# A change to a kernel

A Trainium2 kernel in Tile for eight cores. Each change is traced through the code before it is run; then its result is given, and at the end why.

## The inputs

From the reference program:

~~~python
D_MODEL = 2048
BATCH = 1
SEQ = 256
DEPTH = 2
CHUNK = 64
HEAD_DIM = 64
ROPE_THETA = 10000.0
EPS = 1e-6
NEG_INF = -1e30
A_HEADS = 8
A_BACK = 8
REL_CLIP = 128
A_WIDTH = A_HEADS * HEAD_DIM
B_HEADS = 16
B_KV_HEADS = 2
B_GROUP = B_HEADS // B_KV_HEADS
WINDOW = 128
B_BACK = WINDOW // CHUNK - 1
B_WIDTH = B_HEADS * HEAD_DIM
B_KV_WIDTH = B_KV_HEADS * HEAD_DIM
C_HEADS = 4
C_DIM = HEAD_DIM
C_VDIM = 2 * HEAD_DIM
C_WIDTH = C_HEADS * C_VDIM
Q_BLOCK = 128
MIX_WIDTH = A_WIDTH + B_WIDTH + C_WIDTH
IN_COLS = [A_WIDTH, A_WIDTH, A_WIDTH, B_WIDTH, B_KV_WIDTH, B_KV_WIDTH, C_WIDTH, C_WIDTH, C_WIDTH]
IN_WIDTH = sum(IN_COLS)
D_FF = 4 * D_MODEL
kernel_name = "hybrid_chunk_streaming_encoder"
_drawn_inputs = setup_float32
def setup_float32(seed: int = 0) -> dict:
    key = jax.random.key(0)
    ks = jax.random.split(key, 20)
    f32 = jnp.float32
    def nrm(k, shape, scale):
        return jax.random.normal(k, shape, f32) * scale
    def gain(k, shape):
        return 1.0 + 0.02 * jax.random.normal(k, shape, f32)
    L = DEPTH
    return {
        "x": jax.random.normal(ks[0], (BATCH, SEQ, D_MODEL), f32),
        "norm1_g": gain(ks[1], (L, D_MODEL)),
        "w_in": nrm(ks[2], (L, D_MODEL, IN_WIDTH), D_MODEL ** -0.5),
        "a_qnorm_g": gain(ks[3], (L, HEAD_DIM)),
        "a_knorm_g": gain(ks[4], (L, HEAD_DIM)),
        "a_rel_bias": nrm(ks[5], (L, A_HEADS, 2 * REL_CLIP + 1), 0.1),
        "b_qnorm_g": gain(ks[6], (L, HEAD_DIM)),
        "b_knorm_g": gain(ks[7], (L, HEAD_DIM)),
        "b_sinks": nrm(ks[8], (L, B_HEADS), 0.5),
        "c_qnorm_g": gain(ks[9], (L, C_DIM)),
        "c_knorm_g": gain(ks[10], (L, C_DIM)),
        "c_lambda_q1": nrm(ks[11], (L, C_DIM), 0.1),
        "c_lambda_k1": nrm(ks[12], (L, C_DIM), 0.1),
        "c_lambda_q2": nrm(ks[13], (L, C_DIM), 0.1),
        "c_lambda_k2": nrm(ks[14], (L, C_DIM), 0.1),
        "c_subln_g": gain(ks[15], (L, C_VDIM)),
        "w_out": nrm(ks[16], (L, MIX_WIDTH, D_MODEL), MIX_WIDTH ** -0.5),
        "norm2_g": gain(ks[17], (L, D_MODEL)),
        "w_up": nrm(ks[18], (L, D_MODEL, D_FF), D_MODEL ** -0.5),
        "w_down": nrm(ks[19], (L, D_FF, D_MODEL), D_FF ** -0.5),
    }
def setup_float32(seed=0):
    import zlib
    import numpy as np
    out = dict(_drawn_inputs(seed))
    spreads = {}
    factors = {'norm1_g': 3.223,
     'a_qnorm_g': 8.0,
     'a_knorm_g': 8.0,
     'a_rel_bias': 6.883,
     'b_qnorm_g': 8.0,
     'b_knorm_g': 8.0,
     'b_sinks': 8.0,
     'c_qnorm_g': 5.85,
     'c_knorm_g': 5.398,
     'c_lambda_q1': 4.092,
     'c_lambda_q2': 3.028,
     'c_lambda_k2': 2.67,
     'c_subln_g': 6.217}
    for name, (base, spread) in spreads.items():
        noise = np.random.default_rng([zlib.crc32(name.encode()), seed]).standard_normal(out[name].shape)
        drawn = base * np.exp(spread * noise) if base else spread * noise
        out[name] = __import__('jax').numpy.asarray(drawn.astype(out[name].dtype))
    for name, factor in factors.items():
        out[name] = (out[name] * factor).astype(out[name].dtype)
    return out
def setup_inputs():
    return {k: jnp.asarray(v).astype(jnp.bfloat16) for k, v in setup_float32(0).items()}
~~~

## The kernel

This version passes the check below. Lines that stand in the diff are not repeated here, as marked.

~~~python
import functools
import math
from contextlib import ExitStack
import ml_dtypes
import numpy as np
from concourse import bass, mybir
from concourse.libnrt import (
    PhysicalAddress,
    get_dma_mask_from_physical,
    logical_to_physical_core_id,
)
F32 = mybir.dt.float32
BF = mybir.dt.bfloat16
FH = mybir.dt.float16
ALU = mybir.AluOpType
ACTF = mybir.ActivationFunctionType
AX = mybir.AxisListType
POOL = mybir.EngineType.Pool
EIGHT = ("core_a", "core_b", "hbm")
EPS = 1e-6
D = 2048
def input_shard_spec():
    return {
        "w_out": (None, None, EIGHT),
        "w_up": (None, None, EIGHT),
        "w_down": (None, EIGHT, None),
        "norm2_g": (None, EIGHT),
        "a_rel_bias": (None, EIGHT, None),
        "b_sinks": (None, EIGHT),
    }
@functools.cache
def _peers(parity, phys, logical):
    base = logical - logical % 8
    pds = [logical_to_physical_core_id(base + r, parity, trn_type="TRN2") for r in range(8)]
    masks = [get_dma_mask_from_physical(phys, pd) for pd in pds]
    taken = 0
    out = [None] * 8
    for r in sorted(range(8), key=lambda r: bin(masks[r]).count("1")):
        es = [e for e in range(16) if (masks[r] & ~taken) >> e & 1][:2]
        assert len(es) == 2
        em = sum(1 << e for e in es)
        taken |= em
        pa = PhysicalAddress.from_phys(pds[r])
        out[r] = (pa.rid, pa.pnc, em)
    return out
def kernel(tc, ins, outs):
    nc = tc.nc
    pe, dve, act, pool, sp = nc.tensor, nc.vector, nc.scalar, nc.gpsimd, nc.sync
    x_d, out_d = ins["x"][0], outs[0][0]
    stack = ExitStack()
    with stack:
        P1 = stack.enter_context(tc.sbuf_pool(name="p1", bufs=1))
        PW = stack.enter_context(tc.sbuf_pool(name="pw", bufs=1))
        PT = stack.enter_context(tc.sbuf_pool(name="pt", bufs=2))
        PS = stack.enter_context(tc.psum_pool(name="ps", bufs=1))
        def t1(shape, dt, name):
            return P1.tile(shape, dt, name=name)
        def tt(shape, dt, tag, bufs=2):
            return PT.tile(shape, dt, name=tag, tag=tag, bufs=bufs)
        def acc(shape, dt=F32):
            return PS.tile(shape, dt, name="acc", tag="acc", bufs=4)
        def att(shape, dt=F32):
            return PS.tile(shape, dt, name="att", tag="att", bufs=4)
        pid = sp.partition_id()
        eye = np.eye(128, dtype=np.float32)
        cst = np.zeros((3, 128, 128), np.float32)
# ... lines 67 to 76 stand in the diff
        sn = np.sin(ang)
        sn[:, :32] *= -1.0
        cs_d = nc.inline_tensor(np.stack([np.cos(ang), sn], 1).astype(np.float32), name="ropecs")
        ropecs = t1([128, 2, 2, 64], F32, "ropecs_sb")
        NEG = -8e30
        mk = np.zeros((128, 3, 256), np.float32)
        mk[:64, 0, 64:128] = NEG
        mk[:64, 1, 192:] = NEG
        mk[:64, 1, :64] = NEG
        mk[64:, 1, :128] = NEG
        mk[:64, 2, 192:] = NEG
        mk_d = nc.inline_tensor(mk.astype(ml_dtypes.bfloat16), name="masks")
        mk_sb = t1([128, 3, 256], BF, "mk_sb")
        fac_d = nc.inline_tensor(
# ... lines 91 to 150 stand in the diff
        with nc.allow_non_contiguous_dma("tiny per-partition gains"):
            act.dma_start(out=g2c[:], in_=ins["norm2_g"][:, :].rearrange("l (m p) -> p l m", p=128))
            act.dma_start(out=gsub[:], in_=ins["c_subln_g"][:, :].rearrange("l p -> p l"))
            sp.dma_start(out=g1own[:], in_=ins["norm1_g"][1, bass.ds(pid * 256, 256)].rearrange("(m p) -> p m", p=128))
        ident = cst_sb[:, 0, :]
        antid = cst_sb[:, 1, :]
        ones = cst_sb[:, 2, :]
        onesf = t1([128, 128], F32, "onesf")
        pool.memset(onesf[:], 1.0)
        nhalf = t1([128, 8], F32, "nhalf")
        pool.memset(nhalf[:], -0.5)
        m128 = t1([128, 128], FH, "m128")
        pool.memset(m128[:], 1.0 / 128.0)
        g2f = t1([128, 2, 2], F32, "g2f")
        pool.tensor_copy(g2f[:], g2c[:])
        g1f = t1([128, 2], F32, "g1f")
        pool.tensor_copy(g1f[:], g1own[:])
        gsubf = t1([128, 2], F32, "gsubf")
        lam_init = [0.8 - 0.6 * math.exp(-0.3 * l) for l in range(2)]
        for l in range(2):
            pool.tensor_scalar(gsubf[:, l:l + 1], gsub[:, l:l + 1], 128.0 * (1.0 - lam_init[l]), None, ALU.mult)
        order = [0, 2, 2, 4, 1, 3, 5]
        def rope_tab(l, h):
            ct = tt([128, 7, 64], F32, "ctab", 2)
            st = tt([128, 7, 64], F32, "stab", 2)
            pool.memset(st[:, 0:5:4, :], 0.0)
            for i, g in enumerate(order):
                if g < 2:
                    pool.tensor_copy(ct[:, i, :], gq[:, l, g, :])
                else:
                    pool.tensor_tensor(ct[:, i, :], gq[:, l, g, :], ropecs[:, h, 0, :], ALU.mult)
                    pool.tensor_tensor(st[:, i, 0:32], gq[:, l, g, 32:64], ropecs[:, h, 1, 0:32], ALU.mult)
                    pool.tensor_tensor(st[:, i, 32:64], gq[:, l, g, 0:32], ropecs[:, h, 1, 32:64], ALU.mult)
            return ct, st
        lprod = tt([128, 2, 2, 64], F32, "rl")
        lsum = t1([128, 2, 2], F32, "lsum")
        lfac = t1([128, 2], F32, "lfac")
        for j in range(2):
            dve.tensor_tensor(lprod[:, j], lamv[:, 2 * j], lamv[:, 2 * j + 1], ALU.mult)
        dve.tensor_reduce(lsum[:], lprod[:], AX.X, ALU.add)
        act.activation(lsum[:], lsum[:], ACTF.Exp)
        dve.tensor_tensor(lfac[:], lsum[:, 0], lsum[:, 1], ALU.subtract)
        for l in range(2):
            dve.tensor_scalar(lfac[:, l:l + 1], lfac[:, l:l + 1], lam_init[l], fac_sb[:, 1:2], ALU.add, ALU.mult)
        dve.tensor_scalar(lfac[:], lfac[:], fac_sb[:, 0:1], None, ALU.add)
        nsink = t1([128, 2, 4], F32, "nsink")
        pool.memset(nsink[:], 1e30)
        pool.tensor_scalar(nsink[:, :, 1:3], sink[:], -1.0, None, ALU.mult)
        rev = t1([1, 2, 384], BF, "rev")
        for l in range(2):
            dve.tensor_scalar(rev[:, l, 0:128], biasrow[:, l, 256:257].to_broadcast([1, 128]), 8.0, None, ALU.mult)
            dve.tensor_scalar(rev[:, l, 127:383], biasrow[:, l, 256:0:-1], 8.0, None, ALU.mult)
            dve.memset(rev[:, l, 383:384], 0.0)
        rev_d = nc.dram_tensor("rev_scratch", [2, 384], BF)
        act.dma_start(out=rev_d[:, :].unsqueeze(0), in_=rev[:])
        bias_sb = t1([128, 2, 256], BF, "bias_sb")
        for l in range(2):
# ... lines 208 to 239 stand in the diff
        dve.tensor_copy(g1c[:], g1ps[:])
        rtok0 = []
        for h in range(2):
            for q in range(4):
                ps = acc([128, 4, 128], BF)
                for j in range(4):
# ... lines 246 to 257 stand in the diff
            rtok0.append(ss)
        for h in range(2):
            ps = acc([128, 2, 128], BF)
            for m in range(2):
                pe.transpose(ps[:, m, :], x_own_tok[:, h, 128 * m:128 * m + 128], ident)
            act.copy(x_own[h][:], ps[:])
# ... lines 264 to 277 stand in the diff
            else:
                st = att([128, 1])
                pe.matmul(st[:], lhsT=ss8[0][h][:], rhs=onesf[:8, 0:1], start=True, stop=True)
                dve.tensor_scalar(msq[:], st[:], 1.0 / D, EPS, ALU.mult, ALU.add)
            v = tt([128, 256], FH, f"v{h}", 1)
            VV[h] = v
# ... lines 284 to 289 stand in the diff
            dve.tensor_scalar(me_[:], msq[:], EPS, None, ALU.mult)
            dve.tensor_scalar(s7[:], s7[:], 1.0 / 64, me_[:], ALU.mult, ALU.add)
            pool.tensor_tensor(s7[:], s7[:], nhalf[:, 0:7], ALU.pow)
# ... lines 293 to 306 stand in the diff
            dve.tensor_tensor(hl[:, 0:4, 1, :], a[:, 0:4], hl[:, 0:4, 0, :], ALU.subtract)
            act.copy(hl[:, 4:7, 1, :], a[:, 4:7])
# ... lines 309 to 318 stand in the diff
            dve.tensor_copy(kT[:], tp[:, 4:7, :])
            act.copy(qT[:], tp[:, 0:4, :])
            act.copy(k2T[:], tp2[:])
            KT[h] = (kT, k2T)
            return qT
        def stage_attn(l, h, qT):
            nk = h + 1
            K = 128 * nk
            kmap = [0, 1, 1, 2]
            sc = []
            mx = tt([128, 4], F32, "mx")
            for pr in range(2):
                s = att([128, 2, K])
                for j in range(2):
                    hd = 2 * pr + j
                    if hd == 0:
                        pe.matmul(s[:, j, :], lhsT=antid, rhs=bias_sb[:, l, 256 - K:256], start=True, stop=False)
                        mrow = mk_sb[:, 0, 0:128] if h == 0 else mk_sb[:, 2, :]
                        pe.matmul(s[:, j, :], lhsT=ident, rhs=mrow, start=False, stop=False)
                    else:
                        mrow = mk_sb[:, 0, 0:128] if h == 0 else mk_sb[:, 2 if hd == 3 else 1, :]
                        pe.matmul(s[:, j, :], lhsT=ident, rhs=mrow, start=True, stop=False)
                    for kt in range(nk):
                        kT, k2T = KT[kt]
                        o = s[:, j, 128 * kt:128 * kt + 128]
                        pe.matmul(o, lhsT=qT[:, hd, :], rhs=kT[:, kmap[hd], :], start=False, stop=False)
                        pe.matmul(o, lhsT=qT[0:64, hd, :], rhs=k2T[:, kmap[hd], :], start=False, stop=kt == nk - 1)
                dve.tensor_reduce(mx[:, 2 * pr:2 * pr + 2], s[:], AX.X, ALU.max)
                sc.append(s)
            negm = tt([128, 4], F32, "negm")
            dve.scalar_tensor_tensor(negm[:], mx[:], -0.125, nsink[:, l, :], ALU.mult, ALU.min)
            es = tt([128, 4], F32, "es")
            dve.tensor_tensor(es[:], negm[:], nsink[:, l, :], ALU.subtract)
            act.activation(es[:], es[:], ACTF.Exp)
            sums = tt([128, 4], F32, "sums")
            p = tt([128, 4, K], FH, f"p{h}", 1)
            for hd in range(4):
                act.activation(p[:, hd, :], sc[hd // 2][:, hd % 2, :], ACTF.Exp, bias=negm[:, hd:hd + 1], scale=0.125,
                               accum_out=sums[:, hd:hd + 1])
            dve.tensor_tensor(sums[:], sums[:], es[:], ALU.add)
            rc = tt([128, 4], F32, "rc")
# ... lines 360 to 367 stand in the diff
                for hd in range(4):
                    pe.matmul(pp[:, hd, :], lhsT=p[:, hd, 128 * kt:128 * kt + 128], rhs=dg[:, hd, :], start=True, stop=True)
                pT = tt([128, 4, 128], FH, "pT")
                if kt == 0:
                    dve.tensor_copy(pT[:], pp[:])
                else:
                    act.copy(pT[:], pp[:])
                pts.append(pT)
            oA = att([128, 3, 128])
            voff = [0, 64, 64, 128]
            outs_ = [oA[0:64, 0, :], oA[0:64, 1, :], oA[64:128, 1, :], oA[:, 2, :]]
            for hd in range(4):
                m = 128 if hd == 3 else 64
                for kt in range(nk):
                    pe.matmul(outs_[hd], lhsT=VV[kt][:, voff[hd]:voff[hd] + m], rhs=pts[kt][:, hd, :],
                              start=kt == 0, stop=kt == nk - 1)
# ... lines 384 to 403 stand in the diff
            dve.tensor_tensor(d[:], c[:, :, 0, :], c[:, :, 1, :], ALU.add)
            dsq = tt([128, 4, 128], FH, "cdsq", 1)
            act.activation(dsq[:], d[:], ACTF.Square)
            cm = att([128, 4])
            for k in range(4):
                pe.matmul(cm[:, k:k + 1], lhsT=dsq[:, k, :], rhs=m128[:, 0:1], start=True, stop=True)
            f4 = tt([128, 4], F32, "f4")
# ... lines 411 to 418 stand in the diff
            dve.scalar_tensor_tensor(mc[:], d[:], gsubf[:, l:l + 1], f[:], ALU.mult, ALU.mult)
            w = W["out", l]
            ps = acc([128, 2, 128])
            rhs = [mxA[h][:, k, :] for k in range(4)] + [mxB[h][:, k, :] for k in range(8)] + [mc[:, k, :] for k in range(4)]
            for m in range(2):
                for k in range(16):
                    pe.matmul(ps[:, m, :], lhsT=w[:, k, 128 * m:128 * m + 128], rhs=rhs[k], start=k == 0, stop=k == 15)
            dve.tensor_tensor(x_own[h][:], ps[:], x_own[h][:], ALU.add)
# ... lines 427 to 459 stand in the diff
                pe.matmul(ps[:], lhsT=ident, rhs=yR[h][:, s, :, :], start=s == 0, stop=s == 7)
            st = att([128, 128])
            pe.matmul(st[:], lhsT=onesf[:8, :], rhs=ss8[1][h][:], start=True, stop=True)
            r2b = tt([128, 128], F32, "r2b")
            dve.tensor_scalar(r2b[:], st[:], 1.0 / D, EPS, ALU.mult, ALU.add)
            dve.reciprocal(r2b[:], r2b[:])
            t = tt([128, 2, 128], F32, "yt")
            dve.tensor_tensor(t[:], ps[:], r2b[:].unsqueeze(1).to_broadcast([128, 2, 128]), ALU.mult)
            dve.tensor_tensor(x_own[h][:], t[:], x_own[h][:], ALU.add)
            if l == 0:
# ... lines 470 to 477 stand in the diff
                tp = att([128, 2, 128], BF)
                for m in range(2):
# ... lines 480 to 502 stand in the diff
~~~

## The check

Each version is built for the chip and then run in the instruction-level simulator with its race detector on. The run must end, and the outputs must be finite and agree with the reference within bounds. A version can fail by a data race, a semaphore race, a deadlock, NaN or inf, wrong values, a read of memory that it has not written, or a refusal by the build. The simulator fills memory that was never written with NaN and refuses most reads of bytes that still belong to an earlier tile. Tile gives a tile its slot at its first write; tiles of one tag take their slots in the order in which the code first writes them, while other ready work may be reordered; a deadlock over slots is found when the kernel is built. The race detector takes semaphore waits and drains, with what follows from them, as order. Queue order serves between TensorE's matmuls and transposes, except in the row-tile case below; on another engine it does not order a compute instruction's write after an earlier compute instruction's read, whatever the distance. It also counts as data races, when nothing orders them, two engines on one PSUM bank and 32-partition quadrant, reads included; two matmuls from different row tiles of one tiling mode into one bank and quadrant; and two Pool instructions in which different Q7 cores both read or both write the same 16 partitions, the cores being counted from each operand's start partition. A wait on an engine's compute instruction covers its earlier compute instructions. Most reads of SBUF or PSUM bytes last written under another tensor's name are refused, padding included.

## Change 1, to the kernel above

~~~diff
--- before.py
+++ after.py
@@ -67,10 +67,11 @@
         cst[0] = eye
         cst[1] = eye[::-1]
         cst[2] = 1.0
-        cst_d = nc.inline_tensor(cst.astype(ml_dtypes.bfloat16), name="cst")
-        cst_sb = t1([128, 3, 128], BF, "cst_sb")
-        eyeh_d = nc.inline_tensor(eye.astype(np.float16), name="eyeh")
-        eyeh = t1([128, 128], FH, "eyeh_sb")
+        blob = np.concatenate([c.astype(ml_dtypes.bfloat16) for c in cst]
+                              + [eye.astype(np.float16).view(ml_dtypes.bfloat16)], 1)
+        cst_d = nc.inline_tensor(blob, name="cst")
+        cst_sb = t1([128, 4, 128], BF, "cst_sb")
+        eyeh = cst_sb[:, 3, :].bitcast(FH)
         inv = 1.0 / (10000.0 ** (np.arange(0, 64, 2, dtype=np.float32) / np.float32(64)))
         ang = np.arange(256, dtype=np.float32)[:, None] * inv[None, :].astype(np.float32)
         ang = np.concatenate([ang, ang], -1)
@@ -91,60 +92,79 @@
             np.array([[1.0, 0.0] if r % 2 == 0 else [0.0, -1.0] for r in range(8)], np.float32), name="cfac")
         fac_sb = t1([128, 2], F32, "fac_sb")
         w_in_d, w_out_d, w_up_d, w_dn_d = ins["w_in"], ins["w_out"], ins["w_up"], ins["w_down"]
-        x_tok = PW.tile([128, 2, D], BF, name="mlp", tag="mlp", bufs=8)
-        x_own_tok = t1([128, 2, 256], BF, "x_own_tok")
-        for h in range(2):
-            sp.dma_start(out=x_tok[:, h, :], in_=x_d[128 * h:128 * h + 128, :])
-        act.dma_start(out=cst_sb[:], in_=cst_d[:, :, :].rearrange("c p f -> p c f"))
-        act.dma_start(out=eyeh[:], in_=eyeh_d[:, :])
-        g1rows = t1([16, 128], BF, "g1rows")
-        act.dma_start(out=g1rows[:], in_=ins["norm1_g"][0, :].rearrange("(k p) -> k p", p=128))
-        sp.dma_start(out=x_own_tok[:], in_=x_d[:, bass.ds(pid * 256, 256)].rearrange("(h p) c -> p h c", p=128))
-        def load_w_in(l, eng):
-            tiles = []
-            for ch in range(2):
-                w = PW.tile([128, 8, 704], BF, name="w_in", tag="w_in", bufs=2)
-                src = w_in_d[l, 1024 * ch:1024 * ch + 1024, :].rearrange("(k p) c -> p k c", p=128)
-                segs = [
-                    (0, pid * 64, 64), (64, pid * 128 + 1536, 128), (192, pid * 64 + 2816, 64),
-                    (256, pid * 64 + 512, 64), (320, (pid // 4) * 64 + 2560, 64), (384, pid * 64 + 3328, 64),
-                    (448, pid * 64 + 1024, 64), (512, (pid // 4) * 64 + 2688, 64), (576, (pid // 2) * 128 + 3840, 128),
-                ]
-                for dst, so, n in segs:
-                    eng.dma_start(out=w[:, :, dst:dst + n], in_=src[:, :, bass.ds(so, n)])
-                tiles.append(w)
-            return tiles
+        die = pid // 4
+        oth = (pid + 4) % 8 // 4
+        paced = []
+        def wload(out, in_, pace=True):
+            i = sp.dma_start(out=out, in_=in_)
+            if pace and len(paced) >= 2:
+                tc.add_manual_dep(
+                    i.ins, paced[-2].ins.name,
+                    mybir.DependencyInfo(mybir.DependencyClass.Sync, mybir.DependencyReason.DATA), reason="pace")
+            paced.append(i)
+        def load_w_in(l):
+            qk, vv = [], []
+            rows = [0, 1024] if l == 0 else [die * 1024, oth * 1024]
+            for c in range(2):
+                qk.append(PW.tile([128, 8, 448], BF, name="w_qk", tag="w_qk", bufs=2))
+                vv.append(PW.tile([128, 8, 256], BF, name="w_v", tag="w_v", bufs=2))
+            qsegs = [
+                (0, pid * 64, 64), (64, pid * 128 + 1536, 128), (192, pid * 64 + 2816, 64),
+                (256, pid * 64 + 512, 64), (320, die * 64 + 2560, 64), (384, pid * 64 + 3328, 64),
+            ]
+            vsegs = [(0, pid * 64 + 1024, 64), (64, die * 64 + 2688, 64), (128, (pid // 2) * 128 + 3840, 128)]
+            for tiles, segs in ((qk, qsegs), (vv, vsegs)):
+                for c in range(2):
+                    rs = slice(rows[c], rows[c] + 1024) if l == 0 else bass.ds(rows[c], 1024)
+                    for dst, so, n in segs:
+                        wload(tiles[c][:, :, dst:dst + n],
+                              w_in_d[l, rs, bass.ds(so, n)].rearrange("(k p) c -> p k c", p=128), pace=l > 0)
+            return qk, vv
         def load_w_out(l):
             w = PW.tile([128, 16, 256], BF, name="w_out", tag="w_out", bufs=1)
-            sp.dma_start(out=w[:], in_=w_out_d[l].rearrange("(k p) c -> p k c", p=128))
+            for i in range(2):
+                wload(w[:, 8 * i:8 * i + 8, :],
+                      w_out_d[l, 1024 * i:1024 * i + 1024, :].rearrange("(k p) c -> p k c", p=128))
             return w
         def load_mlp(l):
             ups, dns = [], []
             for i in range(4):
                 w = PW.tile([128, 16, 256], BF, name="mlp", tag="mlp", bufs=8)
-                sp.dma_start(out=w[:], in_=w_up_d[l, :, 256 * i:256 * i + 256].rearrange("(k p) c -> p k c", p=128))
+                for c, off in enumerate((die, oth)):
+                    wload(w[:, 8 * c:8 * c + 8, :], w_up_d[l, bass.ds(off * 1024, 1024), 256 * i:256 * i + 256].rearrange(
+                        "(k p) c -> p k c", p=128))
                 ups.append(w)
             for i in range(4):
                 w = PW.tile([128, 8, 512], BF, name="mlp", tag="mlp", bufs=8)
-                sp.dma_start(out=w[:], in_=w_dn_d[l, :, 512 * i:512 * i + 512].rearrange("(k p) c -> p k c", p=128))
+                off = (oth if i < 2 else die) * 1024 + 512 * (i % 2)
+                for c in range(2):
+                    wload(w[:, 4 * c:4 * c + 4, :], w_dn_d[l, 512 * c:512 * c + 512, bass.ds(off, 512)].rearrange(
+                        "(k p) c -> p k c", p=128))
                 dns.append(w)
             return ups, dns
+        x_tok = PW.tile([128, 2, D], BF, name="mlp", tag="mlp", bufs=8)
+        x_own_tok = t1([128, 2, 256], BF, "x_own_tok")
+        for h in range(2):
+            sp.dma_start(out=x_tok[:, h, :], in_=x_d[128 * h:128 * h + 128, :])
+        act.dma_start(out=cst_sb[:], in_=cst_d[:, :].rearrange("p (c f) -> p c f", c=4))
+        g1rows = t1([16, 128], BF, "g1rows")
+        act.dma_start(out=g1rows[:], in_=ins["norm1_g"][0, :].rearrange("(k p) -> k p", p=128))
         W = {}
-        W["in", 0] = load_w_in(0, sp)
-        act.dma_start(out=ropecs[:], in_=cs_d[:, :, :].rearrange("(h p) c d -> p h c d", p=128))
-        act.dma_start(out=mk_sb[:], in_=mk_d[:, :, :])
-        sp.dma_start(out=fac_sb[:], in_=fac_d[bass.ds(pid, 1), :].partition_broadcast(128) if False else bass.AP(
-            fac_d, pid * 2, [[0, 128], [1, 2]]))
+        W["in", 0] = load_w_in(0)
         gq = t1([128, 2, 6, 64], BF, "gq")
         for i, n in enumerate(["a_qnorm_g", "a_knorm_g", "b_qnorm_g", "b_knorm_g", "c_qnorm_g", "c_knorm_g"]):
             act.dma_start(out=gq[:, :, i, :], in_=bass.AP(ins[n], 0, [[0, 128], [64, 2], [1, 64]]))
+        act.dma_start(out=ropecs[:], in_=cs_d[:, :, :].rearrange("(h p) c d -> p h c d", p=128))
+        act.dma_start(out=mk_sb[:], in_=mk_d[:, :, :])
+        biasrow = t1([1, 2, 257], BF, "biasrow")
+        act.dma_start(out=biasrow[:], in_=ins["a_rel_bias"][:, :, :].rearrange("l o c -> o l c"))
+        sink = t1([128, 2, 2], BF, "sink")
+        act.dma_start(out=sink[:], in_=bass.AP(ins["b_sinks"], 0, [[0, 128], [2, 2], [1, 2]]))
+        sp.dma_start(out=fac_sb[:], in_=bass.AP(fac_d, pid * 2, [[0, 128], [1, 2]]))
+        sp.dma_start(out=x_own_tok[:], in_=x_d[:, bass.ds(pid * 256, 256)].rearrange("(h p) c -> p h c", p=128))
         lamv = t1([128, 4, 2, 64], BF, "lamv")
         for i, n in enumerate(["c_lambda_q1", "c_lambda_k1", "c_lambda_q2", "c_lambda_k2"]):
             act.dma_start(out=lamv[:, i, :, :], in_=bass.AP(ins[n], 0, [[0, 128], [64, 2], [1, 64]]))
-        sink = t1([128, 2, 2], BF, "sink")
-        act.dma_start(out=sink[:], in_=bass.AP(ins["b_sinks"], 0, [[0, 128], [2, 2], [1, 2]]))
-        biasrow = t1([1, 2, 257], BF, "biasrow")
-        act.dma_start(out=biasrow[:], in_=ins["a_rel_bias"][:, :, :].rearrange("l o c -> o l c"))
         g2c = t1([128, 2, 2], BF, "g2c")
         gsub = t1([128, 2], BF, "gsub")
         g1own = t1([128, 2], BF, "g1own")
@@ -208,32 +228,39 @@
             act.dma_start(out=bias_sb[:, l, :], in_=bass.AP(rev_d, 384 * l, [[1, 128], [1, 256]]))
         W["out", 0] = load_w_out(0)
         W["mlp", 0] = load_mlp(0)
-        xA = [t1([128, 16, 128], FH, f"xA{h}") for h in range(2)]
-        xM = [t1([128, 16, 128], FH, f"xM{h}") for h in range(2)]
+        xA = [[t1([128, 8, 128], FH, f"xA{h}{o}") for o in range(2)] for h in range(2)]
+        xM = [[t1([128, 8, 128], FH, f"xM{h}{o}") for o in range(2)] for h in range(2)]
         mxA = [t1([128, 4, 128], FH, f"mxA{h}") for h in range(2)]
         mxB = [t1([128, 8, 128], FH, f"mxB{h}") for h in range(2)]
         mxC = [t1([128, 8, 128], FH, f"mxC{h}") for h in range(2)]
         yR = [t1([128, 8, 2, 128], BF, f"yR{h}") for h in range(2)]
         ss8 = [[t1([8, 128], F32, f"ss{n}{h}") for h in range(2)] for n in range(2)]
         x_own = [t1([128, 2, 128], F32, f"x_own{h}") for h in range(2)]
-        bufs = [*xA, *xM, *mxA, *mxB, *mxC, *yR, *ss8[0], *ss8[1]]
+        bufs = [*xA[0], *xA[1], *xM[0], *xM[1], *mxA, *mxB, *mxC, *yR, *ss8[0], *ss8[1]]
         cc = stack.enter_context(tc.collective(
-            replica_groups=[list(range(8))], shared_outs=[b[:] for b in bufs], sems=24))
+            replica_groups=[list(range(8))], shared_outs=[b[:] for b in bufs], sems=22))
         sem_i = [0]
-        def exchange(pairs_of, acquire):
-            sem = cc.sems[sem_i[0]]
+        def take():
             sem_i[0] += 1
+            return cc.sems[sem_i[0] - 1]
+        def send(pairs_of, sem_own, sem_cross, which=(0, 1)):
             for arm in tc.SwitchCoreId([POOL], n=256):
                 me = arm.logical % 8
                 tr = []
                 for r, (rid, pnc, em) in enumerate(_peers(arm.node_id_4 & 1, arm.pa.phys, arm.logical)):
-                    pieces = [([s], [bass.Dst(d, rid=rid, pnc=pnc, write_sem=sem.sem)]) for s, d in pairs_of(r, me)]
+                    cross = int(r // 4 != me // 4)
+                    if cross not in which:
+                        continue
+                    sem = sem_cross if cross else sem_own
+                    pieces = [([s], [bass.Dst(d, rid=rid, pnc=pnc, write_sem=sem.sem)])
+                              for s, d in pairs_of(r, me, cross)]
                     if len(pieces) == 1:
                         tr.append(bass.RemoteDMATransfer(dma_engine_mask=em, srcs=pieces[0][0], dsts=pieces[0][1]))
                     else:
                         tr.append(bass.RemoteDMATransfer(dma_engine_mask=em, pieces=pieces))
                 cc.remote_dma_fused(tr)
-            cc.wait_inc(sem, 16, acquire=acquire)
+        def arrive(sem, inc, acquire, ns):
+            cc.wait_inc(sem, inc, acquire=[a[:] for a in acquire], expected_ns=ns)
         g1ps = att([128, 16], BF)
         pe.transpose(g1ps[:], g1rows[:], ident[:16, :16])
         g1c = t1([128, 16], F32, "g1c")
@@ -246,12 +273,12 @@
                     k = 4 * q + j
                     pe.transpose(ps[:, j, :], x_tok[:, h, 128 * k:128 * k + 128], ident)
                 if q % 2 == 0:
-                    dve.tensor_tensor(xA[h][:, 4 * q:4 * q + 4, :], ps[:],
+                    dve.tensor_tensor(xA[h][q // 2][:, 4 * (q % 2):4 * (q % 2) + 4, :], ps[:],
                                       g1c[:, 4 * q:4 * q + 4].unsqueeze(2).to_broadcast([128, 4, 128]), ALU.mult)
                 else:
                     for j in range(4):
                         k = 4 * q + j
-                        act.activation(xA[h][:, k, :], ps[:, j, :], ACTF.Copy, scale=g1c[:, k:k + 1])
+                        act.activation(xA[h][k // 8][:, k % 8, :], ps[:, j, :], ACTF.Copy, scale=g1c[:, k:k + 1])
             ss = tt([128, 1], F32, "ss0")
             junk = tt([128, D], BF, "y")
             act.activation(junk[:], x_tok[:, h, :], ACTF.Square, accum_out=ss[:])
@@ -264,14 +291,14 @@
         KT = {}
         VV = {}
         def stage_in(l, h):
-            w = W["in", l]
+            wqk, wv = W["in", l]
             ctab, stab = rope_tab(l, h)
             ps = acc([128, 448])
             pv = acc([128, 256])
             for k in range(16):
-                pe.matmul(ps[:], lhsT=xA[h][:, k, :], rhs=w[k // 8][:, k % 8, 0:448], start=k == 0, stop=k == 15)
+                pe.matmul(ps[:], lhsT=xA[h][k // 8][:, k % 8, :], rhs=wqk[k // 8][:, k % 8, :], start=k == 0, stop=k == 15)
             for k in range(16):
-                pe.matmul(pv[:], lhsT=xA[h][:, k, :], rhs=w[k // 8][:, k % 8, 448:704], start=k == 0, stop=k == 15)
+                pe.matmul(pv[:], lhsT=xA[h][k // 8][:, k % 8, :], rhs=wv[k // 8][:, k % 8, :], start=k == 0, stop=k == 15)
             msq = tt([128, 1], F32, "msq")
             if l == 0:
                 dve.tensor_scalar(msq[:], rtok0[h][:], 1.0 / D, EPS, ALU.mult, ALU.add)
@@ -284,6 +311,9 @@
             sq = tt([128, 7, 64], F32, "sq", 1)
             psv = ps[:].rearrange("p (g d) -> p g d", g=7)
             act.activation(sq[:], psv, ACTF.Square)
+            a = tt([128, 7, 64], F32, "qa", 1)
+            b = tt([128, 7, 64], F32, "qb", 1)
+            dve.tensor_tensor(a[:], psv, ctab[:], ALU.mult)
             s7 = tt([128, 7], F32, "s7")
             dve.tensor_reduce(s7[:], sq[:], AX.X, ALU.add)
             me_ = tt([128, 1], F32, "mse")
@@ -293,14 +323,10 @@
             r = tt([128, 1], F32, "r")
             pool.tensor_tensor(r[:], msq[:], nhalf[:, 0:1], ALU.pow)
             act.activation(v[:], pv[:], ACTF.Copy, scale=r[:])
-            n = tt([128, 7, 64], F32, "n", 1)
-            dve.tensor_tensor(n[:], psv, s7[:].unsqueeze(2).to_broadcast([128, 7, 64]), ALU.mult)
-            a = tt([128, 7, 64], F32, "qa", 1)
-            b = tt([128, 7, 64], F32, "qb", 1)
-            dve.tensor_tensor(a[:], n[:], ctab[:], ALU.mult)
-            pool.tensor_tensor(b[:, :, 0:32], n[:, :, 32:64], stab[:, :, 0:32], ALU.mult)
-            pool.tensor_tensor(b[:, :, 32:64], n[:, :, 0:32], stab[:, :, 32:64], ALU.mult)
+            dve.tensor_tensor(b[:, :, 0:32], psv[:, :, 32:64], stab[:, :, 0:32], ALU.mult)
+            dve.tensor_tensor(b[:, :, 32:64], psv[:, :, 0:32], stab[:, :, 32:64], ALU.mult)
             dve.tensor_tensor(a[:], a[:], b[:], ALU.add)
+            dve.tensor_tensor(a[:], a[:], s7[:].unsqueeze(2).to_broadcast([128, 7, 64]), ALU.mult)
             hl = tt([128, 7, 2, 64], FH, "hl")
             k2 = tt([128, 3, 64], FH, "k2")
             act.copy(hl[:, :, 0, :], a[:])
@@ -309,10 +335,10 @@
             dve.tensor_tensor(k2[:], a[:, 4:7], hl[:, 4:7, 0, :], ALU.subtract)
             tp = att([128, 7, 128], FH)
             for g in range(7):
-                pe.transpose(tp[:, g, :], hl[:, g].rearrange("p a d -> p (a d)"), eyeh[:])
+                pe.transpose(tp[:, g, :], hl[:, g].rearrange("p a d -> p (a d)"), eyeh)
             tp2 = att([64, 3, 128], FH)
             for g in range(3):
-                pe.transpose(tp2[:, g, :], k2[:, g, :], eyeh[:])
+                pe.transpose(tp2[:, g, :], k2[:, g, :], eyeh)
             qT = tt([128, 4, 128], FH, "qT")
             kT = tt([128, 3, 128], FH, f"kT{h}", 1)
             k2T = tt([64, 3, 128], FH, f"k2T{h}", 1)
@@ -360,8 +386,8 @@
             dve.reciprocal(rc[:], sums[:])
             dve.tensor_tensor(rc[:, 3:4], rc[:, 3:4], lfac[:, l:l + 1], ALU.mult)
             dg = tt([128, 4, 128], FH, "dg")
-            for hd in range(4):
-                dve.tensor_scalar(dg[:, hd, :], eyeh[:], rc[:, hd:hd + 1], None, ALU.mult)
+            dve.tensor_tensor(dg[:], eyeh.unsqueeze(1).to_broadcast([128, 4, 128]),
+                              rc[:].unsqueeze(2).to_broadcast([128, 4, 128]), ALU.mult)
             pts = []
             for kt in range(nk):
                 pp = att([128, 4, 128])
@@ -384,20 +410,26 @@
             om = tt([128, 3, 128], FH, "om")
             act.copy(om[0:64, 0, :], oA[0:64, 0, :])
             dve.tensor_copy(om[:, 1:3, :], oA[:, 1:3, :])
-            exchange(lambda r, me: [
+            sem = take()
+            send(lambda r, me, cross: [
+                (om[:, 2, :], mxC[h][:, me, :]),
+                (om[:, 1, :], mxB[h][:, me, :]),
                 (om[0:64, 0, :], mxA[h][64 * (me % 2):64 * (me % 2) + 64, me // 2, :]),
-                (om[:, 1, :], mxB[h][:, me, :]),
-                (om[:, 2, :], mxC[h][:, me, :]),
-            ], [mxA[h][:], mxB[h][:], mxC[h][:]])
-        def send_stats(n, h, x1):
+            ], sem, sem)
+            arrive(sem, 16, [mxA[h], mxB[h], mxC[h]], 6500)
+        def send_x(n, h, xs, buf):
+            s_own, s_cross = take(), take()
+            send(lambda r, me, cross: [(xs[:], buf[h][cross][:, 2 * (me % 4):2 * (me % 4) + 2, :])], s_own, s_cross)
+            arrive(s_own, 8, [buf[h][0]], 1800)
             sq = tt([128, 2, 128], BF, "xsq")
-            act.activation(sq[:], x1[:], ACTF.Square)
+            act.activation(sq[:], x_own[h][:], ACTF.Square)
             st = att([1, 128])
             for m in range(2):
                 pe.matmul(st[:], lhsT=ones[:, 0:1], rhs=sq[:, m, :], start=m == 0, stop=m == 1)
             row = tt([1, 128], F32, "ssrow")
             dve.tensor_copy(row[:], st[:])
-            exchange(lambda r, me: [(row[:], ss8[n][h][me:me + 1, :])], [ss8[n][h][:]])
+            send(lambda r, me, cross: [(row[:], ss8[n][h][me:me + 1, :])], s_cross, s_cross)
+            arrive(s_cross, 24, [buf[h][1], ss8[n][h]], 4500)
         def stage_out(l, h):
             c = mxC[h][:].rearrange("p (h s) t -> p h s t", s=2)
             d = tt([128, 4, 128], F32, "cd", 1)
@@ -411,8 +443,8 @@
             dve.tensor_scalar(f4[:], cm[:], EPS, None, ALU.add)
             pool.tensor_tensor(f4[:], f4[:], nhalf[:, 0:4], ALU.pow)
             fd = tt([128, 4, 128], FH, "dg")
-            for k in range(4):
-                dve.tensor_scalar(fd[:, k, :], eyeh[:], f4[:, k:k + 1], None, ALU.mult)
+            dve.tensor_tensor(fd[:], eyeh.unsqueeze(1).to_broadcast([128, 4, 128]),
+                              f4[:].unsqueeze(2).to_broadcast([128, 4, 128]), ALU.mult)
             f = att([128, 4, 128])
             pe.matmul(f[:], lhsT=m128[:], rhs=fd[:], start=True, stop=True)
             mc = tt([128, 4, 128], FH, "mc")
@@ -427,33 +459,35 @@
             xs = tt([128, 2, 128], FH, "xs")
             for m in range(2):
                 act.activation(xs[:, m, :], x_own[h][:, m, :], ACTF.Copy, scale=g2f[:, l, m:m + 1])
-            exchange(lambda r, me: [(xs[:], xM[h][:, 2 * me:2 * me + 2, :])], [xM[h][:]])
-            send_stats(1, h, x_own[h])
+            send_x(1, h, xs, xM)
         def stage_mlp(l, h):
             ups, dns = W["mlp", l]
             u = tt([128, 8, 128], BF, "u")
+            ps = [acc([128, 4, 128]) for q in range(2)]
+            for c in range(2):
+                for m in range(8):
+                    for k in range(8):
+                        pe.matmul(ps[m // 4][:, m % 4, :],
+                                  lhsT=ups[m // 2][:, 8 * c + k, 128 * (m % 2):128 * (m % 2) + 128],
+                                  rhs=xM[h][c][:, k, :], start=c == 0 and k == 0, stop=c == 1 and k == 7)
             for q in range(2):
-                ps = acc([128, 4, 128])
-                for j in range(4):
-                    m = 4 * q + j
-                    for k in range(16):
-                        pe.matmul(ps[:, j, :], lhsT=ups[m // 2][:, k, 128 * (m % 2):128 * (m % 2) + 128],
-                                  rhs=xM[h][:, k, :], start=k == 0, stop=k == 15)
-                rl = tt([128, 4, 128], F32, "rl")
-                act.activation(rl[:], ps[:], ACTF.Relu)
-                dve.tensor_tensor(u[:, 4 * q:4 * q + 4, :], rl[:], rl[:], ALU.mult)
+                dve.scalar_tensor_tensor(u[:, 4 * q:4 * q + 4, :], ps[q][:], 0.0, ps[q][:], ALU.max, ALU.mult)
             y = tt([128, 16, 128], BF, "y")
-            for q in range(4):
-                ps = acc([128, 4, 128])
-                for j in range(4):
-                    for k in range(8):
-                        pe.matmul(ps[:, j, :], lhsT=dns[q][:, k, 128 * j:128 * j + 128], rhs=u[:, k, :],
-                                  start=k == 0, stop=k == 7)
-                if q % 2 == 0:
-                    dve.tensor_copy(y[:, 4 * q:4 * q + 4, :], ps[:])
-                else:
-                    act.copy(y[:, 4 * q:4 * q + 4, :], ps[:])
-            exchange(lambda r, me: [(y[:, 2 * r:2 * r + 2, :], yR[h][:, me, :, :])], [yR[h][:]])
+            sem = take()
+            for c in range(2):
+                for q in range(2 * c, 2 * c + 2):
+                    ps = acc([128, 4, 128])
+                    for j in range(4):
+                        for k in range(8):
+                            pe.matmul(ps[:, j, :], lhsT=dns[q][:, k, 128 * j:128 * j + 128], rhs=u[:, k, :],
+                                      start=k == 0, stop=k == 7)
+                    if q % 2 == 0:
+                        dve.tensor_copy(y[:, 4 * q:4 * q + 4, :], ps[:])
+                    else:
+                        act.copy(y[:, 4 * q:4 * q + 4, :], ps[:])
+                send(lambda r, me, cross: [(y[:, 8 * (1 - cross) + 2 * (r % 4):8 * (1 - cross) + 2 * (r % 4) + 2, :],
+                                            yR[h][:, me, :, :])], sem, sem, which=(1 - c,))
+            arrive(sem, 16, [yR[h]], 1900)
         def stage_fin(l, h):
             ps = acc([128, 2, 128])
             for s in range(8):
@@ -470,8 +504,7 @@
                 xs = tt([128, 2, 128], FH, "xs")
                 for m in range(2):
                     act.activation(xs[:, m, :], x_own[h][:, m, :], ACTF.Copy, scale=g1f[:, m:m + 1])
-                exchange(lambda r, me: [(xs[:], xA[h][:, 2 * me:2 * me + 2, :])], [xA[h][:]])
-                send_stats(0, h, x_own[h])
+                send_x(0, h, xs, xA)
             else:
                 xb = tt([128, 2, 128], BF, "xb")
                 act.copy(xb[:], x_own[h][:])
@@ -480,23 +513,34 @@
                     pe.transpose(tp[:, m, :], xb[:, m, :], ident)
                 o = tt([128, 256], BF, "oT")
                 dve.tensor_copy(o[:], tp[:].rearrange("p m t -> p (m t)"))
-                fin = xM[h][:].rearrange("p k t -> p (k t)").rearrange("p (r f) -> p r f", r=8).bitcast(BF)
-                exchange(lambda r, me: [(o[:], fin[:, me, :])], [xM[h][:]])
-                sp.dma_start(out=out_d[128 * h:128 * h + 128, :].rearrange("p (r f) -> p r f", r=8), in_=fin)
-        for l in range(2):
-            q0 = stage_in(l, 0)
-            stage_attn(l, 0, q0)
-            q1 = stage_in(l, 1)
-            stage_attn(l, 1, q1)
-            if l == 0:
-                W["in", 1] = load_w_in(1, sp)
-            stage_out(l, 0)
-            stage_out(l, 1)
-            if l == 0:
-                W["out", 1] = load_w_out(1)
-            stage_mlp(l, 0)
-            stage_mlp(l, 1)
-            if l == 0:
-                W["mlp", 1] = load_mlp(1)
-            stage_fin(l, 0)
-            stage_fin(l, 1)
+                sem = take()
+                fin = [xM[h][c][:].rearrange("p k t -> p (k t)").rearrange("p (r f) -> p r f", r=4).bitcast(BF)
+                       for c in range(2)]
+                send(lambda r, me, cross: [(o[:], fin[me // 4][:, me % 4, :])], sem, sem)
+                arrive(sem, 16, xM[h], 5500)
+                for c in range(2):
+                    sp.dma_start(out=out_d[128 * h:128 * h + 128, 1024 * c:1024 * c + 1024].rearrange(
+                        "p (r f) -> p r f", r=4), in_=fin[c])
+        q = stage_in(0, 0)
+        stage_attn(0, 0, q)
+        q = stage_in(0, 1)
+        stage_attn(0, 1, q)
+        W["in", 1] = load_w_in(1)
+        stage_out(0, 0)
+        stage_out(0, 1)
+        W["out", 1] = load_w_out(1)
+        stage_mlp(0, 0)
+        stage_fin(0, 0)
+        q = stage_in(1, 0)
+        stage_attn(1, 0, q)
+        stage_mlp(0, 1)
+        W["mlp", 1] = load_mlp(1)
+        stage_out(1, 0)
+        stage_fin(0, 1)
+        q = stage_in(1, 1)
+        stage_attn(1, 1, q)
+        stage_mlp(1, 0)
+        stage_out(1, 1)
+        stage_fin(1, 0)
+        stage_mlp(1, 1)
+        stage_fin(1, 1)
~~~

### Trace

1. The hunks in order.
- Constants: `cst_sb` becomes [128,4,128] BF, and `eyeh` becomes a bitcast view of its plane 3.
- Loads: `w_in` splits into tags `w_qk` and `w_v` (2 slots each). Two DMAs of distance are imposed through `paced`. `die` and `oth` order the weight rows and columns.
- Exchange: `xA` and `xM` split into two half tiles each, `sems=22`, and `send`/`arrive` replace `exchange`.
- `stage_in`: the rope product is taken from PSUM before the `s7` scale.
- `dg` and `fd`: one broadcast multiply each.
- `send_x`: x and statistics share `s_cross`.
- `stage_mlp`: two `acc` tiles are open together with a c-m-k loop, a fused relu-square, and the send is split by die.
- Final output is in two halves, and the stage order is interleaved across layers.

2. Constants. Is every byte of `eyeh` written under its own name? `blob` concatenates three bf16 blocks and one fp16 block viewed as bf16, giving [128,512]. `act.dma_start(out=cst_sb[:], in_=cst_d[:, :].rearrange("p (c f) -> p c f", c=4))` fills all four planes. The view belongs to `cst_sb`, is 2-byte on both sides, and holds 0x3C00 on the diagonal. The transposes of `hl` and `k2` see FH with FH. That load line closes it.

3. Weight loads. Layer 0 `rows = [0, 1024]` matches `xA[h][q // 2]`, which is absolute. Layer 1 uses `die*1024`, then `oth*1024`. For pid 5: die 1, oth (9 % 8)//4 = 0, so half 0 is rows 1024 on and half 1 is rows 0 on. Columns: q/k segments total 64+128+64+64+64+64 = 448, and v segments 64+64+128 = 256. These are the old offsets, with v shifted by 448.

4. Slots. `mlp` has 8 slots. The first writes are `x_tok`, four ups, then four dns, so the ninth waits for `x_tok`, whose readers are transposes, squares and nothing behind the sp queue. Layer 1 `w_qk` waits on the layer 0 `stage_in` readers, and layer 1 `w_out` on both `stage_out(0, *)`. `load_mlp(1)` comes after `stage_mlp(0, 1)`. Each pace edge points to `paced[-2]`, an earlier DMA. No cycle is visible.

5. Semaphore count. Takes: attention 4, `send_x(1)` 4×2 = 8, MLP 4, `send_x(0)` 2×2 = 4, final 2. The sum is 22, equal to `sems=22`. Each sender gives 2 per transfer, as the old 8 senders and wait of 16 show. `s_own`: 4 senders × 2 = 8, equal to the wait. `s_cross`: 4 cross x sends give 8, and 8 statistics sends give 16, total 24, equal to the wait. A full total cannot be met by a subset, and no semaphore is taken twice.

6. Destinations. Sender me = 5 and receiver r = 1: cross is 1, and the target is `buf[h][1][:, 2:4, :]`. On core 1, half 1 pairs with its `oth` rows 1024 on; subtile 1 is row 1280 = 5×256. Correct. Receiver 6 gets half 0, paired with its `die` rows. Final: `fin[me // 4][:, me % 4, :]`, with 1024 elements / 4 = 256, equal to `o`.

7. Could a remote write land on data still being read? `send_x(1)` of layer 1 overwrites `xM[h]`. It follows the attention exchange, which needs x from all cores, which each send only after `stage_fin(0, h)` consumed `yR` from all. Each core's `y` depends on `u`, hence on all its `xM` reads. The chain of arrivals orders these. `yR[h]` of layer 1 likewise needs `xM` from each peer, sent after that peer's `stage_fin(0, h)` updated `x_own`. Closed by the data dependences.

8. `stage_in`. `a = psv*ctab` and `b` from the swapped halves of `psv` each take one PSUM tensor on VectorE; Pool no longer takes part. The scale `s7` is one value per token and group, so it commutes with the rotation. The broadcast `dg` multiplies a [128,128] identity by a per-head column, the same values as the old loop.

9. `stage_mlp` first loop. `ps = [acc([128, 4, 128]) for q in range(2)]`: each is 4×128×4 B = 2048 B, one whole bank. The flags are `start=c == 0 and k == 0, stop=c == 1 and k == 7`. Does each m's sum over c survive? By hand, bank ps[0]:
- c=0, m=0, k=0: start, bits of the whole bank cleared, columns 0-127 written and their bits set. k=1..7 add.
- c=0, m=1, k=0: start. The Trainium skill's PSUM page states that a first matmul clears the bits over the whole 2 KiB bank on the quadrants written. Columns 0-127 keep data but lose their bits. Columns 128-255 are then summed.
- c=0, m=2 and m=3: the same; after m=3 only columns 384-511 have bits set.
- c=1, m=0, k=0: no start, bit clear, so it overwrites columns 0-127. The eight products of half 0 are lost; k=1..7 add to half 1 alone.
- c=1, m=1, m=2: the same loss.
- c=1, m=3: bits set, so it accumulates all 16 correctly.
In ps[1], m=4, 5, 6 lose half 0 and m=7 is right.

10. Does something restore the partial sums? The old loop ran all 16 k of one m before the next start; the new loop has four groups open in one bank. TensorE keeps matmul order, so no schedule rescues it. Six of eight blocks of `u` use only the own-die half of D, on every core and layer. All numbers stay finite.

11. A second place: `dve.scalar_tensor_tensor(u[:, 4 * q:4 * q + 4, :], ps[q][:], 0.0, ps[q][:], ALU.max, ALU.mult)`. Both tensor inputs are in PSUM. The skill's PSUM page allows one; given two, the second reads as zeros and no error is reported. On the chip this would make `u` zero, again finite and wrong. Whether the builder rejects the form the skill does not say.

12. The rest of `stage_mlp`. c=0 takes dns 0, 1, loaded with `oth` columns, and sends `y[:, 2*(r%4)...]` to cross receivers; c=1 sends `y[:, 8+...]` to own-die ones. Receivers sum all eight `yR` slots. The wait of 16 matches 8×2. Sound.

13. Weighing. The bank-wide clear in step 9 is certain on every schedule and drops half the contraction of six of eight hidden blocks, far outside rounding. The two PSUM inputs give wrong values too, or a refusal if the builder checks that rule. Nothing printed points to a race, a hang or an unwritten read. The forecast is finite, wrong outputs, with a build refusal over the double PSUM operand as the alternative.

Verdict before the run: it gives wrong values (chance of passing: 4 in 100).

### Result

The version was refused by the build.

~~~text
AssertionError: scalar_tensor_tensor: in0 and in1 cannot both be in PSUM; an instruction reads at most one non-scalar input from PSUM (copy one to SBUF first)
~~~

## Trying a fix

Step 11 found it: `scalar_tensor_tensor` takes `ps[q][:]` as in0 and in1, both in PSUM, so one input must come from SBUF. Step 9 found the second fault, which the refusal hid: the later starts in each bank cost six of eight blocks half 0. Each bank needs one start.

~~~diff
--- before.py
+++ after.py
@@ -465,4 +465,6 @@
             u = tt([128, 8, 128], BF, "u")
             ps = [acc([128, 4, 128]) for q in range(2)]
+            for q in range(2):
+                pe.matmul(ps[q][:], lhsT=mk_sb[:, 0, 128:256], rhs=cst_sb[:], start=True, stop=False)
             for c in range(2):
                 for m in range(8):
@@ -470,7 +472,9 @@
                         pe.matmul(ps[m // 4][:, m % 4, :],
                                   lhsT=ups[m // 2][:, 8 * c + k, 128 * (m % 2):128 * (m % 2) + 128],
-                                  rhs=xM[h][c][:, k, :], start=c == 0 and k == 0, stop=c == 1 and k == 7)
+                                  rhs=xM[h][c][:, k, :], start=False, stop=c == 1 and k == 7 and m % 4 == 3)
             for q in range(2):
-                dve.scalar_tensor_tensor(u[:, 4 * q:4 * q + 4, :], ps[q][:], 0.0, ps[q][:], ALU.max, ALU.mult)
+                rl = tt([128, 4, 128], F32, "rl")
+                act.copy(rl[:], ps[q][:])
+                dve.scalar_tensor_tensor(u[:, 4 * q:4 * q + 4, :], rl[:], 0.0, rl[:], ALU.max, ALU.mult)
             y = tt([128, 16, 128], BF, "y")
             sem = take()
~~~

Columns 128 to 255 of mask plane 0 are zero and `cst_sb` is finite, so one matmul per bank writes 512 zeros and sets every bit; all later products add, with the c-m-k order kept. This is the attention's pattern of one wide start and narrower additions. `rl` reuses an existing tag at its former 2048 bytes, while the tag `n` is gone. The main risk is a further fault hidden behind the refusal, in pacing, dynamic slices or the split sends. Chance of passing: 66 in 100.

The patched version passed the check.

The run confirms that the patched version builds and gives right values in the simulator; it was not run on a chip. It does not show the start fault by itself, since no run kept the four starts per bank with the refusal gone. The patch cures both faults and keeps the c-m-k order. It gives up the evacuation in one instruction and adds two matmuls to each `stage_mlp`.

## Why change 1 failed

The build lets an instruction read at most one non-scalar input from PSUM; the message says so, and the Trainium skill's PSUM page gives VectorE the same limit. Before the change, ScalarE's `act.activation(rl[:], ps[:], ACTF.Relu)` read the one PSUM tensor, and VectorE multiplied two SBUF inputs.

The rule for the second fault is on the same page: a matmul with start clears the written-bits of its whole bank on the quadrants it writes, and a later matmul without start overwrites where the bit is clear. The old loop was safe because it ran all 16 k of one m before the next start.

On a chip. The build refuses this version, so no program exists and nothing reaches a chip.

The trace in hindsight. Step 11 found the line and the rule. What went wrong is the weighing in step 13, "The forecast is finite, wrong outputs, with a build refusal over the double PSUM operand as the alternative." An operand's memory space stands in the instruction as written, so the build can check it before a matmul runs, and the check lists a refusal by the build among its outcomes. Ranked by which is met first, step 11 precedes step 9.

Step 10 names the wrong half: `enumerate((die, oth))` and `xM[h][0]` make c=0 the own-die half, and step 9 shows that this half is the one lost. The six blocks would keep only the other die's half.

To carry over. When a change fuses a PSUM evacuation into one VectorE instruction, count its non-scalar PSUM inputs; two are refused at build, and that ranks ahead of any wrong value found in the same loop.
